# A change to a kernel

A Trainium2 kernel in Tile. Each change is traced through the code before it is run; then its result is given, and at the end why.

## The inputs

From the reference program:

~~~python
D_MODEL = 1024
BATCH = 1
SEQ = 256
DEPTH = 1
PLE_DIM = 256
EPS = 1e-6
ROPE_THETA = 10000.0
MOBA_HEADS = 8
MOBA_HEAD_DIM = 64
MOBA_BLOCK = 256
MOBA_TOPK = 3
MOBA_Q_CHUNK = 16
MOBA_WIDTH = MOBA_HEADS * MOBA_HEAD_DIM
MLA_HEADS = 8
MLA_Q_LORA = 256
MLA_KV_LORA = 128
MLA_NOPE_DIM = 64
MLA_ROPE_DIM = 32
MLA_V_DIM = 64
MLA_QK_DIM = MLA_NOPE_DIM + MLA_ROPE_DIM
MLA_WIDTH = MLA_HEADS * MLA_V_DIM
MLA_Q_BLOCK = 128
N_EXPERTS = 32
TOP_K = 4
D_EXPERT = 1024
SWIGLU_LIMIT = 7.0
SWIGLU_ALPHA = 1.702
EXPERT_ROW_BLOCK = 128
IN_SPLITS = (MOBA_WIDTH, MOBA_WIDTH, MOBA_WIDTH, MLA_Q_LORA, MLA_KV_LORA, MLA_ROPE_DIM, D_MODEL, D_MODEL)
D_IN = 3 * MOBA_WIDTH + MLA_Q_LORA + MLA_KV_LORA + MLA_ROPE_DIM + 2 * D_MODEL
DEPTH_2 = 2
CONV_WIDTH = D_MODEL // 2
CONV_HEADS = 8
CONV_K = 3
POOL_WIDTH = D_MODEL // 2
POOL_WINDOWS = (2, 4, 8, 16)
POOL_GROUPS = len(POOL_WINDOWS)
POOL_GROUP_DIM = POOL_WIDTH // POOL_GROUPS
MIX_WIDTH = CONV_WIDTH + POOL_WIDTH
def setup_inputs(seed=0):
    out = dict(first_inputs(seed))
    for name, value in second_inputs(seed + 1).items():
        if name != "x":
            out[name + "_2"] = value
    return out
def setup_inputs(seed=0):
    import zlib
    import numpy as np
    out = dict(_drawn_inputs(seed))
    spreads = {}
    factors = {'moba_q_norm': 3.107,
     'moba_k_norm': 3.696,
     'mla_q_lat_norm': 6.933,
     'mla_kv_lat_norm': 4.156,
     'mla_q_norm': 2.918,
     'mla_k_norm': 4.051,
     'b_gate_up': 7.992,
     'b_down': 8.0,
     'g_ple': 39.664,
     'b_ada_2': 3.136,
     'g_post_2': 4.135}
    for name, (base, spread) in spreads.items():
        noise = np.random.default_rng([zlib.crc32(name.encode()), seed]).standard_normal(out[name].shape)
        drawn = base * np.exp(spread * noise) if base else spread * noise
        out[name] = __import__('jax').numpy.asarray(drawn.astype(out[name].dtype))
    for name, factor in factors.items():
        out[name] = (out[name] * factor).astype(out[name].dtype)
    return out
~~~

## The kernel

This version passes the check below. Parts that the changes do not touch are left out, as marked.

~~~python
from contextlib import ExitStack, nullcontext
import numpy as np
import concourse.bass as bass
import concourse.tile as tile
from concourse import mybir
from concourse.bass import ds
from concourse._compat import with_exitstack
F32 = mybir.dt.float32
FR = mybir.dt.float32r
BF = mybir.dt.bfloat16
I32 = mybir.dt.int32
U32 = mybir.dt.uint32
AF = mybir.ActivationFunctionType
OP = mybir.AluOpType
AX = mybir.AxisListType.X
S, D, P = 256, 1024, 128
NT, KD = S // P, D // P
H, HD, NOPE, ROPE, QK = 8, 64, 64, 32, 96
NE, DE, TOPK = 32, 1024, 4
SL = 64
NFL = NE * 3
NLIST = 16
EPS = 1e-6
NEG = -1e30
WINDOWS = (2, 4, 8, 16)
C_ID, C_TRI, C_IO, C_E, C_P = 0, 128, 256, 384, 416
C_CA, C_SA, C_CB, C_SB, C_PI, C_MASK, C_FS, C_J = 424, 488, 552, 584, 616, 680, 808, 904
C_FC = 920
C_N = 922
COLS = (("g_mix", 8), ("c_2", 8), ("mla_q_lat_norm", 2), ("mla_kv_lat_norm", 1), ("g_ffn", 8), ("g_ple", 8),
# ... lines 31 to 35 left out
V_N = _n
ROWS = (("moba_q_norm", HD), ("moba_k_norm", HD), ("mla_q_norm", QK), ("mla_k_norm", QK), ("b_router", NE))
# ... lines 38 to 41 left out
R_N = _n
def constants():
# ... lines 44 to 47 left out
    c[:, C_IO:C_IO + P] = np.tile(np.arange(SL), 2)
# ... lines 49 to 60 left out
    c[:NFL, C_FC] = np.tile(np.arange(NE), 3)
# ... lines 62 to 64 left out
    def by_part(n):
        if n == "g_rows":
            return inp["g_ffn"].reshape(2, P, 4).transpose(1, 2, 0).reshape(P, KD)
        v = inp[n].reshape(-1)
        if v.size == QK:
            v = np.concatenate([v[:NOPE], np.ones(P - NOPE, np.float32)])
        return v.reshape(-1, P).T
# ... lines 72 to 84 left out
def block_kernel(ctx: ExitStack, tc: tile.TileContext, a, out, dbg=None, ne=NE):
    nc = tc.nc
    dbg = dbg or {}
    perm = ctx.enter_context(tc.tile_pool(name="perm", bufs=1))
    work = ctx.enter_context(tc.tile_pool(name="work", bufs=2))
    psum = ctx.enter_context(tc.tile_pool(name="psum", bufs=5, space=bass.MemoryType.PSUM))
    phase, early = {}, {}
    def bank():
        return psum.tile([P, 512], F32, name="bank", tag="bank", bufs=4)
    def bulk():
        return psum.tile([P, 512], F32, name="bulk", tag="bulk", bufs=3)
    def spare():
        return psum.tile([P, 512], F32, name="spare", tag="spare", bufs=1)
    def slot(tag, n=2048, dt=F32):
        return phase["pool"].tile([P, n], dt, name=tag, tag=tag, bufs=1)
    def pair(at=None):
        if at is not None:
            return at if isinstance(at, list) else (at[:, 0:1024], at[:, 1024:2048])
        if early.get("pair"):
            return early["pair"].pop(0)
        return [phase["pool"].tile([P, 1024], FR, name=n, tag=n, bufs=phase["pairs"]) for n in ("hi", "lo")]
    def raw_slot(n=1024):
        if early.get("raw"):
            return early["raw"].pop(0)
        return phase["pool"].tile([P, 1024], F32, name="raw", tag="raw", bufs=phase["raws"])
    def ada_slot(dt=F32):
        if early.get("adr"):
            return early["adr"].pop(0)
        return phase["pool"].tile([P, 1024], dt, name="adr", tag="adr", bufs=3)
    def mid(shape, dt=F32):
        return work.tile(shape, dt, name="mid", tag="mid", bufs=8)
    def small(shape, dt=F32):
        return work.tile(shape, dt, name="small", tag="small", bufs=4)
    def tiny(shape, name, dt=F32):
        return work.tile(shape, dt, name=name, tag="tiny", bufs=14)
    def show(name, ap):
        if name in dbg:
            nc.sync.dma_start(dbg[name], ap.bitcast(F32) if ap.dtype == FR else ap)
    def mm(o, l, r, start, stop):
        nc.tensor.matmul(o, l, r, start=start, stop=stop)
    def mm3(o, l, r, start, stop):
        mm(o, l[0], r[0], start, False)
        mm(o, l[0], r[1], False, False)
        mm(o, l[1], r[0], False, stop)
    def split(raw, dst, eng=None):
        nc.scalar.copy(dst[0], raw)
        n = raw.shape[-1]
        w = n if eng is None or len(raw.shape) > 2 else min(n, 512)
        for c0 in range(0, n, w):
            cs = slice(c0, min(n, c0 + w))
            (eng or nc.vector).tensor_sub(dst[1][..., cs], raw[..., cs], dst[0][..., cs].bitcast(F32))
    def load(src, cn, size=2048, at=None):
        nk = src.shape[0] // P
        kn = min(nk, size // cn)
        parts = {}
        def piece(i):
            if i not in parts:
                raw = (at[i % len(at)] if at else raw_slot())[:, :kn * cn].rearrange("p (k n) -> p k n", k=kn)
                nc.sync.dma_start(raw, src[i * kn * P:(i + 1) * kn * P].rearrange("(k p) n -> p k n", p=P))
                parts[i] = raw
            return parts[i]
        for i in range(nk // kn if not at else min(len(at), nk // kn)):
            piece(i)
        return lambda k, c0, c1: piece(k // kn)[:, k % kn, c0:c1]
    def load_rows(src, cn, r, room, lazy=False):
        blocks = src.rearrange("(b p r) n -> b p r n", p=P, r=r)
        parts, come = {}, {}
        def fetch(raw, rows, b, j):
            raw = raw.rearrange("p (r n) -> p r n", n=cn)
            for o in range(0, raw.shape[1], rows):
                nc.sync.dma_start(raw[:, o:o + rows], blocks[b, :, j + o:j + o + rows])
            for o in range(raw.shape[1]):
                parts[b, j + o] = raw[:, o]
# ... lines 158 to 166 left out
        def get(b, j, c0, c1):
            if (b, j) not in parts:
                fetch(*come[b, j])
            return parts[b, j][:, c0:c1]
        return get
    def load_split(src, cn, order=None, room=(), eng=None, gains=None, later=None, raws=None):
        nk = src.shape[0] // P
        kn = min(nk, 1024 // cn)
        parts, room = {}, dict(room)
        for i in order or range(nk // kn):
# ... lines 177 to 181 left out
            if gains:
                g = vc(gains, i)
                nc.scalar.activation(dst[0], raw, AF.Copy, scale=g)
                later.append((nc.vector.scalar_tensor_tensor, dst[1], raw, g, dst[0].bitcast(F32), OP.mult, OP.subtract))
            else:
                split(raw, dst, eng[i] if isinstance(eng, list) else eng)
            parts[i] = [v.rearrange("p (k n) -> p k n", k=kn) for v in dst]
        return lambda k, c0, c1: tuple(v[:, k % kn, c0:c1] for v in parts[k // kn])
    X = perm.tile([P, NT, D], F32, name="X")
    XS = perm.tile([P, NT, D], F32, name="XS", tag="XS")
    bgu = perm.tile([P, 2 * DE], F32, name="bgu", tag="bg")
    p1 = tc.tile_pool(name="p1", bufs=1, reuse_waits="tile")
    phase.update(pool=p1.__enter__(), raws=5, pairs=6)
    tiles = {"adr": [ada_slot() for _ in range(3)]}
# ... lines 196 to 198 left out
    SG = [slot(s).rearrange("p (m n) -> p m n", m=8) for s in ("s6", "s7")]
    tiles["pair"] = [pair() for _ in range(6)]
    hh, hl = [slot(s, dt=FR).rearrange("p (k n) -> p k n", k=KD) for s in ("s0", "s1")]
    tiles["raw"].append(tiles["adr"].pop())
    early.update(tiles)
    VC = perm.tile([P, V_N], F32, name="VC")
    nc.scalar.dma_start(VC, a["cols"])
    w_in = a["w_in"][0]
    def vc(name, k=0, n=1):
        return VC[:, VCOL[name] + k:VCOL[name] + k + n]
    def bcol(name, k, n, w):
        return vc(name, k, n).unsqueeze(2).to_broadcast([P, n, w])
    def load_x(k0, n, room=None):
        raw = ada_slot()[:, :n * S] if room is None else room
        raw = raw.rearrange("p (k n) -> p k n", k=n)
        nc.sync.dma_start(raw, a["xT"][:, k0:k0 + n])
        for i in range(n):
            k, g = k0 + i, vc("g_mix", k0 + i)
            nc.scalar.activation(hh[:, k], raw[:, i], AF.Copy, scale=g)
            nc.vector.scalar_tensor_tensor(hl[:, k], raw[:, i], g, hh[:, k].bitcast(F32), op0=OP.mult, op1=OP.subtract)
    mhalf = perm.tile([P, 16], F32, name="mhalf")
# ... lines 220 to 222 left out
    def load_lat(k0, n):
        w = load_split(w_in[k0 * P:(k0 + n) * P, 1536:1952], 416)
        w_lat.update({k0 + i: (w, i) for i in range(n)})
# ... lines 226 to 233 left out
    XB = bgu.rearrange("p (t d) -> p t d", t=NT)
    nc.sync.dma_start(XB, x_rows)
    w_first = load_split(w_in[:, 0:256], 256)
    cst = perm.tile([P, C_N], F32, name="cst")
    nc.sync.dma_start(cst, a["cst"])
    GB = perm.tile([P, R_N], F32, name="GB")
    nc.sync.dma_start(GB, a["rows"])
    ident = cst[:, C_ID:C_ID + P]
    ones = perm.tile([P, P], F32, name="ones")
    nc.gpsimd.memset(ones, 1.0)
    onesr = perm.tile([P, P], FR, name="onesr")
    nc.gpsimd.tensor_copy(onesr, ones)
    def mean_eps(ss, n, w, eng=None):
        m = tiny([P, w], "nm")
        (eng or nc.gpsimd).tensor_scalar(m, ss, 1.0 / n, EPS, op0=OP.mult, op1=OP.add)
        return m
    def root(m):
        r = tiny(list(m.shape), "nr")
        nc.gpsimd.tensor_tensor(r, m, mhalf[:, :m.shape[1]], op=OP.pow)
        return r
    def row_rstd(src, n=D):
        ss = tiny([P, 1], "ss")
        junk = mid([P, D], BF)
        nc.scalar.activation(junk[:, :n], src, AF.Square, accum_out=ss)
        return root(mean_eps(ss, n, 1))
    QK_A = bgu.rearrange("p (t i n) -> p t i n", t=NT, i=2)
    VA, VB = [vv[:, i:i + 1024].rearrange("p (t n) -> p t n", t=NT) for i in (0, 1024)]
    yraw = XS.rearrange("p t n -> p (t n)")
    LAT = yraw[:, 0:832].rearrange("p (t n) -> p t n", t=NT)
    cT = yraw[:, 832:832 + 768].rearrange("p (k n) -> p k n", k=3)
    def hcol(t):
        return lambda k: (hh[:, k, t * P:(t + 1) * P], hl[:, k, t * P:(t + 1) * P])
    pl = [bulk() for _ in range(NT)]
    for k in range(KD):
        for t in range(NT):
            mm3(pl[t][:, :416], hcol(t)(k), w_lat[k][0](w_lat[k][1], 0, 416), k == 0, k == KD - 1)
    RS = [row_rstd(XB[:, t]) for t in range(NT)]
    for t in range(NT):
        nc.scalar.activation(LAT[:, t], pl[t][:, :416], AF.Copy, scale=RS[t])
    cact = perm.tile([P, 8], F32, name="cact")
# ... lines 274 to 276 left out
    def proj_a(dst, c0, first=None):
        for o in (0, 256):
            w = first if first and o == 0 else load_split(w_in[:, c0 + o:c0 + o + 256], 256)
            pos = [bulk(), spare() if first and o == 0 else bulk()]
            for k in range(KD):
                for t in range(NT):
                    mm3(pos[t][:, :256], hcol(t)(k), w(k, 0, 256), k == 0, k == KD - 1)
            for t in range(NT):
                nc.scalar.activation(dst[:, t, o:o + 256], pos[t][:, :256], AF.Copy, scale=RS[t])
    identb = perm.tile([P, P], BF, name="identb")
    maskb = perm.tile([P, P], BF, name="maskb")
    nc.gpsimd.tensor_copy(identb, ident)
    nc.gpsimd.tensor_copy(maskb, cst[:, C_MASK:C_MASK + P])
    def tables(T, gname, off, half_, cc, cs):
        g = GB[:, RCOL[gname] + off:RCOL[gname] + off + 2 * half_]
        for t in range(NT):
            co, si = cst[:, cc + t * half_:cc + (t + 1) * half_], cst[:, cs + t * half_:cs + (t + 1) * half_]
            nc.gpsimd.tensor_mul(T[:, t, 0, :half_], g[:, :half_], co)
            nc.gpsimd.tensor_mul(T[:, t, 0, half_:], g[:, half_:], co)
            nc.gpsimd.tensor_mul(T[:, t, 1, :half_], g[:, half_:], si)
            nc.gpsimd.tensor_scalar(T[:, t, 1, :half_], T[:, t, 1, :half_], -1.0, None, op0=OP.mult)
            nc.gpsimd.tensor_mul(T[:, t, 1, half_:], g[:, :half_], si)
        return T
    TBR = perm.tile([P, 512], F32, name="TBR", tag="TB")
    TB = [tables(TBR[:, i * 128:(i + 1) * 128].rearrange("p (t i n) -> p t i n", t=NT, i=2), n, 64, 16, C_CB, C_SB)
# ... lines 302 to 304 left out
    SP_ = perm.tile([P, NT], F32, name="SP_")
    KR = perm.tile([P, NT, ROPE], F32, name="KR")
    QKB = [v.rearrange("p (i h n) -> p i h n", i=2, h=4) for v in (QKB0, X.rearrange("p t n -> p (t n)"))]
# ... lines 308 to 330 left out
    def rope(dst, src, T, half_, eng=None):
        nh = src.shape[1]
        s = mid([P, 512])[:, :nh * 2 * half_].rearrange("p (h d) -> p h d", h=nh)
        nc.vector.tensor_mul(s[:, :, :half_], src[:, :, half_:], T[:, 1, None, :half_].to_broadcast([P, nh, half_]))
        nc.vector.tensor_mul(s[:, :, half_:], src[:, :, :half_], T[:, 1, None, half_:].to_broadcast([P, nh, half_]))
        (eng or nc.vector).tensor_mul(dst, src, T[:, 0, None, :].to_broadcast([P, nh, 2 * half_]))
        nc.vector.tensor_add(dst, dst, s)
    def head_root(src, hd, extra=None):
        ss, d = tiny([P, H], "ssh"), src.shape[2]
        for h0 in (0, 4):
            sq = mid([P, 4, d])
            nc.scalar.activation(sq, src[:, h0:h0 + 4], AF.Square)
            nc.vector.reduce_sum(ss[:, h0:h0 + 4], sq, axis=AX)
        if extra is not None:
            nc.vector.tensor_scalar(ss, ss, extra, None, op0=OP.add)
        return root(mean_eps(ss, hd, H)).unsqueeze(2)
    roots_a, marks = [], []
    def heads_b(t):
        QR = SG[t].rearrange("p m n -> p (m n)")[:, :2 * H * QK].rearrange("p (i h d) -> p i h d", i=2, h=H)
# ... lines 350 to 376 left out
    RSB = TBR[:, 256:512]
    pb = bulk()
    for t in range(NT):
        dg = work.tile([P, P], F32, name="dg", tag="dg", bufs=2)
# ... lines 381 to 383 left out
    TA = perm.tile([P, NT, 2, 2, HD], F32, name="TA", tag="TA")
# ... lines 385 to 389 left out
    QT_A = qkT[:, :2048].rearrange("p (i k n) -> p i k n", i=2, k=4)
    def heads_a(t):
        h3 = [QK_A[:, t, i].rearrange("p (h d) -> p h d", h=H) for i in range(2)]
        rs = [head_root(h3[i], HD) for i in range(2)]
        roots_a.append(nc.cur_bb.bb.instructions[-1])
        for i in range(2):
            ro = mid([P, 512])
# ... lines 397 to 399 left out
            if i == 1:
                marks.append(nc.cur_bb.bb.instructions[-1])
            pt = bank()
            for k in range(4):
# ... lines 404 to 407 left out
    def scores(hp, q_of, k_of, scale):
# ... lines 409 to 426 left out
        for t in range(NT):
            for j in range(2):
                nc.scalar.activation(prs[t][:, j], prs[t][:, j], AF.Copy, scale=ri[:, t, j:j + 1])
        marks.append(nc.cur_bb.bb.instructions[-1])
        return prs
    def values(hp, prs, Vt, dst):
        PTs = []
        for j in range(2):
            PT = mid([P, 3, P])
            PTs.append(PT)
            pt = bank()
            nc.tensor.transpose(pt[:, :P], prs[0][:, j], ident)
# ... lines 439 to 441 left out
        py = bank()
# ... lines 443 to 450 left out
    def attention(q_of, k_of, scale, Vt, room):
        dst, prev = [u.rearrange("p (k n) -> p k n", k=4) for u in pair(room)], None
        for hp in range(4):
            prs = scores(hp, q_of, k_of, scale)
            if prev:
                values(*prev)
            prev = (hp, prs, Vt, dst)
        values(*prev)
        return dst
    proj_a(VA, 1024)
    YB = attention(lambda h, t: QKB[h // 4][:QK, 0, h % 4, t * P:(t + 1) * P],
                   lambda h, n: QKB[h // 4][:QK, 1, h % 4, 0:n], QK ** -0.5, VB,
                   perm.tile([P, NT * D], FR, name="YB", tag="XS"))
    def row64(T, h, n0, n1):
        return T[(h % 2) * 64:(h % 2) * 64 + 64, h // 2, n0:n1]
    YA = attention(lambda h, t: row64(QT_A[:, 0], h, t * P, (t + 1) * P),
                   lambda h, n: row64(QT_A[:, 1], h, 0, n), HD ** -0.5, VA, slot("s3", dt=FR))
    MODC = perm.tile([P, 2, 16], F32, name="MODC")
    def ada_acc(l, c, e):
        acc = work.tile([P, 512], F32, name="acc", tag="acc", bufs=2)
# ... lines 471 to 502 left out
    def ada_cols(l, c):
        acc, pa = ada_acc(l, c, nc.vector if l or c else nc.scalar), spare()
        for j in range(4):
            mm(pa[:, j:j + 1], acc[:, j * P:(j + 1) * P], ones[:, 0:1], True, True)
        nc.vector.tensor_add(MODC[:, l, c * 4:c * 4 + 4], pa[:, 0:4], vc("b_ada_2", l * 24 + c * 4, 4))
        if c == 3:
            nc.vector.scalar_tensor_tensor(MODC[:, l, 8:16], MODC[:, l, 8:16], 1.0, vc("g_pre_2", l * 8, 8),
                                           op0=OP.add, op1=OP.mult)
    for c in range(8):
        with tc.issue_after(roots_a[-1]) if c >= 2 else nullcontext():
            w = load_split(w_in[:, 1952 + c * 256:1952 + (c + 1) * 256], 256, eng=nc.gpsimd if c >= 2 else nc.vector)
        pos = [bulk() for _ in range(2)]
        for k in range(KD):
            for j in range(2):
                mm3(pos[j][:, :S], w(k, j * P, (j + 1) * P), (hh[:, k], hl[:, k]), k == 0, k == KD - 1)
        for j in range(2):
            nc.vector.tensor_mul(SG[c // 4][:, (c % 4) * 2 + j], pos[j][:, :S], RSB)
        with tc.issue_after(marks[c]):
            ada_cols(c // 4, c % 4)
    show("MODC", MODC)
    def branch_weights(n):
        ws = [load_split(a[n][0][:, c:c + 256], 256, eng=nc.gpsimd) for c in range(0, D, 256)]
        return lambda k, c0, c1: ws[c0 // 256](k, c0 % 256, c0 % 256 + c1 - c0)
    wbb = branch_weights("w_branch_b")
    wba = branch_weights("w_branch_a")
    for m in range(0, KD, 4):
        for v in SG:
            nc.scalar.activation(v[:, m:m + 4], v[:, m:m + 4], AF.Tanh, scale=0.5)
    mh, ml = [slot(s, dt=FR).rearrange("p (k n) -> p k n", k=KD) for s in ("s0", "s1")]
    for w, y, i in ((wbb, YB, 1), (wba, YA, 0)):
        for m in range(KD):
            pa = bulk()[:, :S]
            for k in range(4):
                mm3(pa, w(k, m * P, (m + 1) * P), (y[0][:, k], y[1][:, k]), k == 0, k == 3)
            nc.vector.scalar_tensor_tensor(SG[i][:, m], SG[i][:, m], 1.0, pa, op0=OP.add, op1=OP.mult)
            if i == 0:
                ta = small([P, S])
                nc.vector.tensor_add(ta, SG[0][:, m], SG[1][:, m])
                nc.scalar.copy(mh[:, m], ta)
                nc.gpsimd.tensor_sub(ml[:, m], ta, mh[:, m].bitcast(F32))
    nc.sync.dma_start(X, x_rows)
    XS = perm.tile([P, NT, D], F32, name="XS", tag="XS")
    yraw = XS.rearrange("p t n -> p (t n)")
    wo = load_split(a["w_out"][0], D, raws={7: lambda: yraw[:, :DE]},
                    eng=[nc.vector if k in (0, 3) else nc.gpsimd for k in range(KD)])
    wr = perm.tile([P, KD, NE], F32, name="wr")
    nc.sync.dma_start(wr, a["w_router"][0].rearrange("(k p) n -> p k n", p=P))
    nc.gpsimd.tensor_mul(wr, wr, bcol("g_ffn", 0, KD, NE))
    bg = perm.tile([P, 2 * DE], FR, name="BIAS", tag="bg")
    BIAS = bg[:, :DE]
    BD = [perm.tile([P, 512], F32, name="BD", tag="TA"), perm.tile([P, 512], F32, name="BD", tag="TB")]
    for h in range(2):
        nc.scalar.dma_start(BD[h][NE:2 * NE], a["b_down"][0, :, h * 512:(h + 1) * 512])
    ONE = bg[:, DE:DE + 2 * NE].rearrange("p (e h) -> p e h", h=2)
    sel = [bg[:, DE + 256 * (i + 1):DE + 256 * (i + 1) + P].rearrange("p (h n) -> p h n", h=2) for i in range(2)]
    for h in range(2):
        nc.gpsimd.tensor_add(ONE[:, :, h], ident[:, 2 * h * NE:(2 * h + 1) * NE], ident[:, (2 * h + 1) * NE:(2 * h + 2) * NE])
    nc.scalar.dma_start(yraw[:, DE:], a["bias"])
    nc.scalar.copy(BIAS, yraw[:, DE:])
    for q in (1, 3):
        rows = slice(q * NE, (q + 1) * NE)
        nc.vector.tensor_sub(BIAS[rows], yraw[rows, DE:], BIAS[rows].bitcast(F32))
    SW = perm.tile([P, NT, 2 * NE], F32, name="SW")
    SEL, W = SW[:, :, :NE], SW[:, :, NE:]
    RM = perm.tile([P, NT, NE], F32, name="RM")
    tri = cst[:, C_TRI:C_TRI + P]
    io64 = cst[:, C_IO:C_IO + SL]
    io64d = cst[:, C_IO:C_IO + P]
    def half_T(t, h):
        pt, XT = bank(), mid([P, 4, P])
        for k in range(4):
            nc.tensor.transpose(pt[:, k * P:(k + 1) * P], X[:, t, (h * 4 + k) * P:(h * 4 + k + 1) * P], ident)
        (nc.vector.tensor_copy if h else nc.scalar.copy)(XT, pt.rearrange("p (k n) -> p k n", k=4))
        return XT
    def logits(XT, h, pl):
        for k in range(4):
            mm(pl[:, :NE], XT[:, k], wr[:, h * 4 + k], h == 0 and k == 0, h == 1 and k == 3)
    def route(t, ss, pl):
        m = tiny([P, 1], "m2")
        nc.gpsimd.tensor_scalar(m, ss[:, 1:2], 1.0 / D, ss[:, 0:1], op0=OP.mult, op1=OP.add)
        r = root(m)
        lg = tiny([P, NE], "lg")
        nc.vector.scalar_tensor_tensor(lg, pl[:, :NE], r, GB[:, RCOL["b_router"]:RCOL["b_router"] + NE],
                                       op0=OP.mult, op1=OP.add)
        top, idx, ixf = tiny([P, 8], "top"), tiny([P, 8], "idx", U32), tiny([P, TOPK], "ixf")
        nc.vector.max(out=top, in_=lg)
        nc.vector.max_index(out=idx, in_max=top, in_values=lg)
        nc.vector.tensor_copy(ixf, idx[:, :TOPK])
        eq = small([P, TOPK, NE])
        nc.vector.tensor_tensor(eq, cst[:, None, C_E:C_E + NE].to_broadcast([P, TOPK, NE]),
                                ixf.unsqueeze(2).to_broadcast([P, TOPK, NE]), op=OP.is_equal)
        nc.vector.reduce_sum(SEL[:, t], eq.rearrange("p j e -> p e j"), axis=AX)
        pc = pl[:, P:]
        mm(pc[:, :NE], tri, SEL[:, t], True, t == 0)
        if t:
            mm(pc[:, :NE], ones, SEL[:, 0], False, True)
        R = tiny([P, NE], "R")
        nc.vector.scalar_tensor_tensor(R, pc[:, :NE], 1000.0, SEL[:, t], op0=OP.add, op1=OP.mult)
        nc.vector.tensor_scalar(RM[:, t], R, -1000.0, None, op0=OP.add)
        nc.vector.tensor_scalar(XS[:, t], X[:, t], r, None, op0=OP.mult)
        nm, ex, es, ei = tiny([P, 1], "nm"), tiny([P, TOPK], "ex"), tiny([P, 1], "es"), tiny([P, 1], "ei")
        nc.gpsimd.tensor_scalar(nm, top[:, 0:1], -1.0, None, op0=OP.mult)
        nc.scalar.activation(ex, top[:, :TOPK], AF.Exp, bias=nm, accum_out=es)
        nc.vector.reciprocal(ei, es)
        nc.gpsimd.tensor_scalar(ex, ex, ei, None, op0=OP.mult)
        nc.gpsimd.tensor_mul(eq, eq, ex.unsqueeze(2).to_broadcast([P, TOPK, NE]))
        nc.vector.reduce_sum(W[:, t], eq.rearrange("p j e -> p e j"), axis=AX)
    pos = [[bulk(), bulk()], [bulk(), spare()]]
    def out_product(k, t, h):
        mm3(pos[t][h], (mh[:, k, t * P:(t + 1) * P], ml[:, k, t * P:(t + 1) * P]), wo(k, h * 512, (h + 1) * 512),
            k == 0, k == KD - 1)
    for k in range(KD // 2):
        for t in range(NT):
            for h in range(2):
                out_product(k, t, h)
    rt = []
    for t in range(NT):
        ss, XTs = tiny([P, 2], "ssr"), []
        for h in range(2):
            for k in range(KD // 2, KD):
                out_product(k, t, h)
            xv = X[:, t, h * 512:(h + 1) * 512]
            nc.vector.scalar_tensor_tensor(xv, pos[t][h], 0.5, xv, op0=OP.mult, op1=OP.add)
            nc.scalar.activation(mid([P, 512], BF), xv, AF.Square, accum_out=ss[:, h:h + 1])
            if h == 0:
                nc.gpsimd.tensor_scalar(ss[:, 0:1], ss[:, 0:1], 1.0 / D, EPS, op0=OP.mult, op1=OP.add)
            XTs.append(half_T(t, h))
            if t == 0:
                pl = pl if h else bulk()
                logits(XTs[h], h, pl)
        if t:
            route(0, *rt)
            pl = bulk()
            for h in range(2):
                logits(XTs[h], h, pl)
            route(1, ss, pl)
        rt = (ss, pl)
    show("x1", X)
    show("W", W)
    show("RM", RM)
    LST = perm.tile([P, 2, NLIST], F32, name="LST")
    LSI = perm.tile([P, NLIST + 1], I32, name="LSI")
    def further_list():
        pc = bank()
        for t in range(NT):
            mm(pc[:, :NE], ones, SEL[:, t], t == 0, t == NT - 1)
        cnt = tiny([P, NE], "cnt")
        nc.vector.tensor_copy(cnt, pc[:, :NE])
        flag = small([P, 3, NE])
        nc.vector.tensor_tensor(flag, cnt[:, None, :].to_broadcast([P, 3, NE]),
                                cst[:, C_FS:C_FS + NFL].rearrange("p (s e) -> p s e", s=3), op=OP.is_gt)
        fl = flag.rearrange("p s e -> p (s e)")
        pt = bank()
        nc.tensor.transpose(pt[:NFL, :P], fl, ident)
        flT = small([P, P])
        nc.vector.tensor_copy(flT[:NFL], pt[:NFL, :P])
        pp = bank()
        mm(pp[:NFL, 0:1], cst[:NFL, C_TRI:C_TRI + NFL], flT[:NFL, 0:1], True, True)
        mm(pp[:, 128:129], flT[:NFL], ones[:NFL, 0:1], True, True)
        pos, oh = tiny([P, 1], "pos"), tiny([P, NLIST], "oh")
        nc.vector.scalar_tensor_tensor(pos[:NFL], pp[:NFL, 0:1], 1.0, flT[:NFL, 0:1], op0=OP.add, op1=OP.mult)
        nc.vector.tensor_scalar(pos[:NFL], pos[:NFL], -1.0, None, op0=OP.add)
        nc.vector.tensor_scalar(oh[:NFL], cst[:NFL, C_J:C_J + NLIST], pos[:NFL], None, op0=OP.is_equal)
        pl = bank()
        for i in range(2):
            mm(pl[:, i * NLIST:(i + 1) * NLIST], cst[:NFL, C_FC + i:C_FC + i + 1].to_broadcast([NFL, P]), oh[:NFL], True, True)
        nc.vector.tensor_copy(LST, pl[:, :2 * NLIST].rearrange("p (i n) -> p i n", i=2))
        nc.vector.tensor_copy(LSI[:, :NLIST], pl[:, :NLIST])
        nc.vector.tensor_copy(LSI[:, NLIST:NLIST + 1], pp[:, 128:129])
    def down_biases():
        WT = small([P, NT, P])
        for t in range(NT):
            pt = bank()
            nc.tensor.transpose(pt[:2 * NE, :P], SW[:, t], ident)
            nc.vector.tensor_copy(WT[NE:2 * NE, t], pt[NE:2 * NE, :P])
            for h in range(2):
                pb = bank()
                mm(pb, WT[NE:2 * NE, t], BD[h][NE:2 * NE], True, True)
                xv = X[:, t, h * 512:(h + 1) * 512]
                nc.vector.tensor_add(xv, xv, pb)
    def places(ow, t, q):
        return ow[:, t, 0::3] if q == 0 else ow[:, t, 1:3]
    def gather(rank, wgt, q, ow):
        OH = work.tile([P, NT, SL], F32, name="OH", tag="OH", bufs=2)
        pX = bulk()
        for t in range(NT):
            nc.vector.tensor_scalar(OH[:, t], io64, rank(t), None, op0=OP.is_equal)
        for t in range(NT):
            for g in range(2):
                mm(pX[g * SL:(g + 1) * SL], OH[:, t], XS[:, t, g * 512:(g + 1) * 512], t == 0, t == NT - 1)
        XT = mid([P, 512])
        nc.scalar.copy(XT, pX)
        pt = bulk()
        for c in range(4):
            nc.tensor.transpose(pt[:, c * P:(c + 1) * P], XT[:, c::4], ident)
        XG = mid([P, 4, 2, SL])
        nc.vector.tensor_mul(XG.rearrange("p c g n -> p (c g) n"), pt.rearrange("p (k n) -> p k n", k=KD),
                             bcol("g_rows", 0, KD, SL))
        for t in range(NT):
            nc.vector.tensor_scalar(places(ow, t, q), io64d.rearrange("p (i n) -> p i n", i=2), rank(t), wgt(t),
                                    op0=OP.is_equal, op1=OP.mult)
        return XG
    def turn(ow):
        pT = bank()
        for i in range(2):
            for t in range(NT):
                nc.tensor.transpose(pT[:, (i * NT + t) * P:(i * NT + t + 1) * P],
                                    ow[:, t, 2 * i:2 * i + 2].rearrange("p c n -> p (c n)"), ident)
        OT, ws = mid([P, 2, S], FR), tiny([P, 2], "ws")
        p3_ = pT.rearrange("p (i n) -> p i n", i=2)
        nc.vector.tensor_scalar(OT, p3_, 0.0, None, op0=OP.is_gt)
        nc.vector.reduce_sum(ws, p3_, axis=AX)
        return OT, ws
    late = []
    def weights(gu_src, dn_src, room, lazy=False):
        return load_rows(gu_src, 2 * DE, 4, room, lazy), load_rows(dn_src, D, 8, lambda b: room(2), lazy)
    def expert(XG, q, biassel, gu, dn, Y, between):
        pG, pU = bank(), bank()
        for i, pb in enumerate((pG, pU)):
            mm(pb, biassel, BIAS[:, i * 512:(i + 1) * 512], True, False)
        for k in range(KD):
            b, j = k // 4, k % 4
            for i, pb in enumerate((pG, pU)):
                w = gu(b, j, i * DE, (i + 1) * DE).rearrange("p (n h j) -> p n h j", h=2, j=4)
                for h in range(2):
                    mm(pb[h * SL:(h + 1) * SL], XG[:, j, b], w[:, :, h], False, k == KD - 1)
        gu_end = nc.cur_bb.bb.instructions[-1]
        g_, u, sg = mid([P, 512]), mid([P, 512]), mid([P, 512])
        nc.vector.tensor_scalar(g_, pG, 7.0, None, op0=OP.min)
        nc.vector.tensor_scalar(u, pU, 7.0, -7.0, op0=OP.min, op1=OP.max)
        nc.scalar.activation(sg, g_, AF.Sigmoid, scale=1.702)
        nc.vector.scalar_tensor_tensor(u, u, 1.0, g_, op0=OP.add, op1=OP.mult)
        nc.vector.tensor_mul(u, u, sg)
        with tc.issue_after(gu_end):
            while late:
                late.pop()()
            OT, ws = between()
        ph = bank()
        for c in range(4):
            nc.tensor.transpose(ph[:, c * P:(c + 1) * P], u[:, c::4], ident)
        hT = mid([P, 4, P])
        nc.scalar.copy(hT, ph.rearrange("p (c n) -> p c n", c=4))
        py = bank()
        for j in range(8):
            for g in range(2):
                h = g ^ q
                mm(py[g * SL:(g + 1) * SL], hT[:, j % 4, (j // 4) * SL:(j // 4 + 1) * SL],
                   dn(0, j, h * 512, (h + 1) * 512), j == 0, j == 7)
        for g in range(2):
            h, sl = g ^ q, slice(g * SL, (g + 1) * SL)
            nc.scalar.activation(Y[sl, 0, h], py[sl], AF.Copy, scale=ws[sl, h:h + 1])
            nc.vector.scalar_tensor_tensor(Y[sl, 1, h], py[sl], ws[sl, h:h + 1], Y[sl, 0, h].bitcast(F32),
                                           op0=OP.mult, op1=OP.subtract)
        return OT, ws
    def combine(OT, Y, alone=False):
        for t in range(NT):
            for h in range(2):
                pc, sl = bulk(), slice(h * SL, (h + 1) * SL) if alone else slice(0, P)
                for i in range(2):
                    mm(pc, OT[sl, h, t * P:(t + 1) * P], Y[sl, i, h], i == 0, i == 1)
                xv = X[:, t, h * 512:(h + 1) * 512]
                nc.vector.tensor_add(xv, xv, pc)
    def ow_tile():
        return outs.tile([P, NT, 4, SL], F32, name="OW", tag="OW", bufs=2)
    def y_tile():
        return outs.tile([P, 2, 2, 512], FR, name="Y", tag="Y", bufs=1)
    def rank_of(e):
        return lambda t: RM[:, t, e:e + 1], lambda t: W[:, t, e:e + 1]
    pair_ = {}
    def static_expert(e, XG):
        q, nxt = e % 2, []
        def between():
            if e + 1 < ne:
                if q:
                    pair_["next"] = ow_tile()
                nxt.append(gather(*rank_of(e + 1), 1 - q, pair_["next" if q else "ow"]))
            return (pair_["OT"], pair_["ws"]) if q else turn(pair_["ow"])
        if q == 0:
            pair_["Y"] = y_tile()
        bs = sel[e % 2]
        nc.gpsimd.tensor_copy(bs, ONE[:, e, :, None].bitcast(F32).to_broadcast([P, 2, SL]))
        gu, dn = weights(a["w_gate_up"][0, e], a["w_down"][0, e], ring_room(e))
        pair_["OT"], pair_["ws"] = expert(XG, q, bs.rearrange("p h n -> p (h n)"), gu, dn, pair_["Y"], between)
        if q:
            OT, Y = pair_["OT"], pair_["Y"]
            if e + 1 < ne:
                late.append(lambda: combine(OT, Y))
                pair_["ow"] = pair_["next"]
            else:
                combine(OT, Y)
        return nxt[0] if nxt else None
    def further_block(j):
        ej = nc.sync.value_load(LSI[0:1, ds(j, 1)], min_val=0, max_val=NE - 1)
        es = work.tile([P, 4], F32, name="esel", bufs=1)
        nc.vector.tensor_copy(es[:, 0:1], LST[:, 0, ds(j, 1)])
        nc.vector.tensor_copy(es[:, 1:2], LST[:, 1, ds(j, 1)])
        eqe = work.tile([P, NE], F32, name="eqe", bufs=1)
        nc.vector.tensor_scalar(eqe, cst[:, C_E:C_E + NE], es[:, 0:1], None, op0=OP.is_equal)
        rw = work.tile([P, 2, NT], F32, name="rw", bufs=1)
        pick = work.tile([P, 2, NT, NE], F32, name="pick", bufs=1)
        for i, src in enumerate((RM, W)):
            nc.vector.tensor_mul(pick[:, i], src, eqe[:, None, :].to_broadcast([P, NT, NE]))
            nc.vector.reduce_sum(rw[:, i], pick[:, i], axis=AX)
        nc.vector.tensor_scalar(rw[:, 0], rw[:, 0], es[:, 1:2], None, op0=OP.subtract)
        nc.vector.tensor_mul(pick[:, 0], ONE.bitcast(F32).rearrange("p e h -> p h e"),
                             eqe[:, None, :].to_broadcast([P, 2, NE]))
        nc.vector.reduce_sum(es[:, 2:4], pick[:, 0], axis=AX)
        bs = sel[0]
        nc.vector.tensor_copy(bs, es[:, 2:4, None].to_broadcast([P, 2, SL]))
        ow, Y = ow_far, Y_far
        XG = gather(lambda t: rw[:, 0, t:t + 1], lambda t: rw[:, 1, t:t + 1], 0, ow)
        gu, dn = weights(a["w_gate_up"][0, ds(ej, 1)].rearrange("o d n -> (o d) n"),
                         a["w_down"][0, ds(ej, 1)].rearrange("o d n -> (o d) n"),
                         lambda b: [(further[i % 2][:, :2048], 1 if b < 2 else 2) for i in range(4)], lazy=True)
        OT, _ = expert(XG, 0, bs.rearrange("p h n -> p (h n)"), gu, dn, Y, lambda: turn(ow))
        combine(OT, Y, alone=True)
    p1.__exit__(None, None, None)
    outs_ = tc.tile_pool(name="outs", bufs=1, reuse_waits="tile")
    outs = outs_.__enter__()
    pair_["ow"] = ow_tile()
    ring = {}
    def ring_of(n, size):
        if ring:
            ring["pool"].__exit__(None, None, None)
        ring["pool"] = tc.tile_pool(name=f"ring{n}", bufs=1, reuse_waits="tile")
        ring.update(tiles=ring["pool"].__enter__(), n=n, size=size, next=0)
    def ring_tile():
        ring["next"] += 1
        return ring["tiles"].tile([P, ring["size"]], F32, name="raw2", tag=f"raw2_{(ring['next'] - 1) % ring['n']}")
    def ring_room(e):
        def room(b):
            rows = 8192 // (D if b == 2 else 2 * DE)
            if e < 2:
                return [(ring_tile(), rows // 2) for _ in range(2)]
            return [(ring_tile(), rows // 4 if e == ne - 1 and b else rows)]
        return room
    ready = gather(*rank_of(0), 0, pair_["ow"])
    for e in range(ne):
        if e == 0:
            ring_of(8, 4096)
        elif e == 2:
            ring_of(4, 8192)
        if e == max(ne - 2, 0):
            pr = ring_tile()
            wpp, pT_ = load(a["w_ple_proj"][0], D, at=[pr[:, :2048]]), pr[:, 2048:2560].rearrange("p (k n) -> p k n", k=2)
            nc.sync.dma_start(pT_, a["pT"])
        ready = static_expert(e, ready)
        if e == max(ne - 2, 0):
            PP = [[perm.tile([P, 512], F32, name="PP", tag=n) for n in ("TA", "TB")],
                  [work.tile([P, 512], F32, name="PP", tag="acc", bufs=2) for _ in range(2)]]
            for t in range(NT):
                for h in range(2):
                    po = spare()
                    for k in range(2):
                        mm(po, pT_[:, k, t * P:(t + 1) * P], wpp(k, h * 512, (h + 1) * 512), k == 0, k == 1)
                    nc.scalar.copy(PP[t][h], po)
        if e == min(18, ne - 1):
            down_biases()
        if e == min(22, ne - 2):
            further_list()
    ring["pool"].__exit__(None, None, None)
    outs_.__exit__(None, None, None)
    p3 = tc.tile_pool(name="p3", bufs=1, reuse_waits="tile")
    phase.update(pool=p3.__enter__(), raws=5, pairs=6)
    N_PUW = 4 * (16 + S) + 4 * S
    room = [slot("se", dt=FR), slot("Yh", dt=FR)]
    further = [slot("sd")]
    tiles = {"raw": [raw_slot() for _ in range(5)], "adr": []}
    tiles["raw"] += [ada_slot() for _ in range(3)]
    further.append(slot("sc", N_PUW))
    tiles["pair"] = [pair() for _ in range(6)]
    early.update(tiles)
    Y_far = slot("Yl", dt=FR).rearrange("p (i h n) -> p i h n", i=2, h=2)
    ow_far = slot("sb")[:, :NT * 4 * SL].rearrange("p (t c n) -> p t c n", t=NT, c=4)
    lows = []
    wg = load_split(a["w_ple_gate"][0], D, room=enumerate(room), gains="g_ple", later=lows)
    n = nc.values_load(LSI[0:1, NLIST:NLIST + 1], min_val=0, max_val=NLIST)
    with tc.If(n > 0):
        with tc.For_i(0, n, 1) as j:
            further_block(j)
    show("LSI", LSI)
    show("x2", X)
    wp = XS[:, :, 512:]
    for l in range(2):
        nc.sync.dma_start(wp[:, l].rearrange("p (g n) -> p g n", g=4), a["w_pool_2"][l].rearrange("g c d -> c g d"))
    def wide(s, dt=FR):
        return slot(s, N_PUW if s in ("sa", "sc") else 2048, dt)
    def h_pair(*ss):
        return [wide(s)[:, :2048].rearrange("p (k n) -> p k n", k=KD) for s in ss]
    def split_T(t, dst, src, scale_of=None, bias_of=None):
        ts = slice(t * P, (t + 1) * P)
        for k0 in (0, 4):
            pt = bank()
            p = pt.rearrange("p (k n) -> p k n", k=4)
            for k in range(4):
                nc.tensor.transpose(p[:, k], src(k0 + k), ident)
            turned = nc.cur_bb.bb.instructions[-1]
            hi, lo = [d[:, k0:k0 + 4, ts] for d in dst]
            if scale_of is None:
                nc.scalar.copy(hi, p)
                nc.vector.tensor_sub(lo, p, hi.bitcast(F32))
                continue
            v = mid([P, 4, P])
            for k in range(4):
                sc, bi = scale_of(k0 + k), bias_of(k0 + k)
                if k0:
                    nc.vector.tensor_scalar(v[:, k], p[:, k], sc, bi, op0=OP.mult, op1=OP.add)
                else:
                    nc.scalar.activation(v[:, k], p[:, k], AF.Identity, scale=sc, bias=bi)
            nc.scalar.copy(hi, v)
            nc.vector.tensor_sub(lo, v, hi.bitcast(F32))
        return turned
    def products(ks, f, turned, late, free=None, behind=None):
        rounds = [(k, h) for k in ks[:4] for h in range(2)] + [(k, h) for h in range(2) for k in ks[4:]]
        n = len(rounds) if free is None else free
        for k, h in rounds[:min(n, len(rounds) - late)]:
            f(k, h)
        if behind is not None:
            with tc.issue_after(behind):
                for k, h in rounds[n:-late]:
                    f(k, h)
        with tc.issue_after(turned):
            for k, h in rounds[-late:]:
                f(k, h)
    h3 = h_pair("sa", "sb")
    rs3 = []
    def low(i):
        f, lo, raw, g, hi, o0, o1 = lows[i]
        if i < 2:
            nc.gpsimd.tensor_scalar(raw, raw, g, None, op0=OP.mult)
            for c in (0, 512):
                nc.gpsimd.tensor_sub(lo[:, c:c + 512], raw[:, c:c + 512], hi[:, c:c + 512])
        else:
            f(lo, raw, g, hi, op0=o0, op1=o1)
    for i in range(4):
        low(i)
    for t in range(NT):
        split_T(t, h3, lambda k: X[:, t, k * P:(k + 1) * P])
        if t == 0:
            for i in range(4, 8):
                low(i)
        rs3.append(row_rstd(X[:, t]))
    def sum_sq(t, ss):
        return lambda h: nc.scalar.activation(mid([P, 512], BF), X[:, t, h * 512:(h + 1) * 512], AF.Square,
                                              accum_out=ss[:, h:h + 1])
    roots, halved, summed = [], [], []
    def normed(l, t, ss, hm):
        summed.append(nc.cur_bb.bb.instructions[-1])
        m, m2 = mean_eps(ss[:, 0:1], D, 1), tiny([P, 1], "m2")
        nc.gpsimd.tensor_scalar(m2, ss[:, 1:2], 1.0 / D, m, op0=OP.mult, op1=OP.add)
        r = root(m2)
        roots.append(nc.cur_bb.bb.instructions[-1])
        xs = []
        for c0 in (0, 512):
            xs.append(mid([P, 512]))
            nc.vector.tensor_scalar(xs[-1], X[:, t, c0:c0 + 512], r, None, op0=OP.mult)
        turned = split_T(t, hm, lambda k: xs[k // 4][:, (k % 4) * P:(k % 4 + 1) * P], lambda k: MODC[:, l, 8 + k:9 + k],
                         lambda k: MODC[:, l, k:k + 1])
        halved.append(nc.cur_bb.bb.instructions[-1])
        return turned
    def gates_of(l):
        room = [[(0, perm.tile([P, 2048], FR, name="more", tag="bg")), (1, [ada_slot(FR) for _ in range(2)])], [], []]
        return [load_split(a["w_in_2"][l][:, c0:c0 + 256], 256, room=room[i], eng=nc.vector if i else nc.gpsimd)
                for i, c0 in enumerate((3 * 512, 3 * 512 + 256, 5 * 512))]
    hm = h_pair("sc", "sd")
    for t in range(NT):
        ss = tiny([P, 2], "ssx")
        sq = sum_sq(t, ss)
        pos, ks = [bulk(), spare() if t else bulk()], (2, 3, 4, 5, 6, 7, 0, 1)
        def ple(k, h):
            mm3(pos[h], tuple(v[:, k, t * P:(t + 1) * P] for v in h3), wg(k, h * 512, (h + 1) * 512), k == ks[0], k == ks[-1])
        if t:
            products(ks, ple, turned, 1, 4, t0_end)
            wgs = gates_of(0)
        else:
            for k, h in [(k, h) for k in ks for h in range(2)]:
                ple(k, h)
            t0_end = nc.cur_bb.bb.instructions[-1]
        for h in range(2):
            hs, po = slice(h * 512, (h + 1) * 512), pos[h]
            sg = mid([P, 512])
            nc.scalar.activation(sg, po, AF.Sigmoid, scale=rs3[t])
            nc.vector.tensor_mul(sg, sg, PP[t][h])
            nc.vector.tensor_add(X[:, t, hs], X[:, t, hs], sg)
            sq(h)
        turned = normed(0, t, ss, hm)
    show("x3", X)
    for l in range(2):
        wi = a["w_in_2"][l]
        s_pu, s_post, s_y = (("sa", "sb", "se"), ("sc", "sd", "sb"))[l]
        G, GP = XS[:, :, :512], perm.tile([P, NT, 256], F32, name="GP", tag="TA")
        for t in range(NT):
            for dst, ws in ((G[:, t], wgs[:2]), (GP[:, t], wgs[2:])):
                n = 256 * len(ws)
                po, sg = bulk()[:, :n], mid([P, n])
                with tc.issue_after(turned) if t == 0 and len(ws) == 1 else nullcontext():
                    for o, w in enumerate(ws):
                        for k in range(KD):
                            mm3(po[:, o * 256:(o + 1) * 256], tuple(v[:, k, t * P:(t + 1) * P] for v in hm), w(k, 0, 256),
                                k == 0, k == KD - 1)
                nc.scalar.activation(sg, po, AF.Sigmoid)
                nc.vector.tensor_mul(dst, sg, po)
        def gate(dst, g, j):
            pt = bank()[:, :S]
            for t in range(NT):
                nc.tensor.transpose(pt[:, t * P:(t + 1) * P], g[:, t, j * P:(j + 1) * P], ident)
            nc.vector.tensor_mul(dst, dst, pt)
        def project(part, js=(0, 2), first=None):
            for j in js:
                c0 = part * 512 + j * P
                w = first if first and j == js[0] else load_split(wi[:, c0:c0 + 256], 256)
                pos = [bulk() for _ in range(2)]
                for k in range(KD):
                    for i in range(2):
                        mm3(pos[i][:, :S], w(k, i * P, (i + 1) * P), (hm[0][:, k], hm[1][:, k]), k == 0, k == KD - 1)
                for i in range(2):
                    yield j + i, pos[i][:, :S]
        def wcv(i, j):
            return vc("w_conv_2", l * 12 + i * 4 + j)
        PUW = wide(s_pu, F32)
        PU = PUW[:, :4 * (16 + S)].rearrange("p (j n) -> p j n", j=4)
        PW = PUW[:, 4 * (16 + S):].rearrange("p (j n) -> p j n", j=4)
        nc.gpsimd.memset(PU[:, :, :16], 0.0)
# ... lines 1026 to 1039 left out
        Y = slot(s_y).rearrange("p (k n) -> p k n", k=KD)
        Yh, Yl = [slot(s, dt=FR).rearrange("p (k n) -> p k n", k=KD) for s in ("Yh", "Yl")]
        sgs = []
        for j, po in project(5, (2,)):
            sgs.append(small([P, S]))
            nc.scalar.activation(sgs[-1], po, AF.Sigmoid)
            nc.vector.tensor_mul(sgs[-1], sgs[-1], po)
# ... lines 1047 to 1055 left out
        CU = PU[:, :, 16:]
# ... lines 1057 to 1071 left out
        GATE = post[:, 1]
# ... lines 1073 to 1085 left out
        for t in range(NT):
# ... lines 1087 to 1089 left out
            def project_out(k, h):
                mm3(pos[h], (Yh[:, k, t * P:(t + 1) * P], Yl[:, k, t * P:(t + 1) * P]), wo(k, h * 512, (h + 1) * 512),
                    k == ks[0], k == ks[-1])
# ... lines 1093 to 1099 left out
            for h in range(2):
                nc.scalar.activation(mid([P, 512], BF), pos[h], AF.Square, accum_out=ss[:, h:h + 1])
                yg.append(mid([P, 512]))
                nc.vector.tensor_mul(yg[h], pos[h], GATE[:, h * 512:(h + 1) * 512])
            m, m2 = mean_eps(ss[:, 0:1], D, 1), tiny([P, 1], "m2")
# ... lines 1105 to 1120 left out
_INS = ["x", "w_in", "w_uq", "w_ukv", "w_branch_a", "w_branch_b", "w_out", "w_router", "w_gate_up", "b_gate_up",
        "w_down", "b_down", "w_ple_gate", "w_ple_proj", "w_ada_2", "w_in_2", "w_pool_2", "w_out_2"]
def kernel(**inputs):
# ... lines 1124 to 1130 left out
    for name, v in given.items():
        arrays[f"in_{name}_dram"] = v
        args[name] = nc.dram_tensor(f"in_{name}_dram", v.shape, mybir.dt.from_np(v.dtype), kind="ExternalInput").ap()
    out = nc.dram_tensor("out_0_dram", (1, S, D), F32, kind="ExternalOutput").ap()
# ... lines 1135 to 1139 left out
~~~

## The check

Each version is built for the chip and then run in the instruction-level simulator with its race detector on. The run must end, and the outputs must be finite and agree with the reference within bounds. A version can fail by a data race, a semaphore race, a deadlock, NaN or inf, wrong values, a read of memory that it has not written, or a refusal by the build. The simulator fills memory that was never written with NaN and refuses most reads of bytes that still belong to an earlier tile. Tile gives a tile its slot at its first write; tiles of one tag take their slots in the order in which the code first writes them, while other ready work may be reordered; a deadlock over slots is found when the kernel is built. The race detector takes semaphore waits and drains, with what follows from them, as order. Queue order serves between TensorE's matmuls and transposes, except in the row-tile case below; on another engine it does not order a compute instruction's write after an earlier compute instruction's read, whatever the distance. It also counts as data races, when nothing orders them, two engines on one PSUM bank and 32-partition quadrant, reads included; two matmuls from different row tiles of one tiling mode into one bank and quadrant; and two Pool instructions in which different Q7 cores both read or both write the same 16 partitions, the cores being counted from each operand's start partition. A wait on an engine's compute instruction covers its earlier compute instructions. Most reads of SBUF or PSUM bytes last written under another tensor's name are refused, padding included.

## Change 1, to the kernel above

~~~diff
--- before.py
+++ after.py
@@ -842,12 +842,12 @@
             ring_of(8, 4096)
         elif e == 2:
             ring_of(4, 8192)
-        if e == max(ne - 2, 0):
+        if e == max(ne - 4, 0):
             pr = ring_tile()
             wpp, pT_ = load(a["w_ple_proj"][0], D, at=[pr[:, :2048]]), pr[:, 2048:2560].rearrange("p (k n) -> p k n", k=2)
             nc.sync.dma_start(pT_, a["pT"])
         ready = static_expert(e, ready)
-        if e == max(ne - 2, 0):
+        if e == max(ne - 4, 0):
             PP = [[perm.tile([P, 512], F32, name="PP", tag=n) for n in ("TA", "TB")],
                   [work.tile([P, 512], F32, name="PP", tag="acc", bufs=2) for _ in range(2)]]
             for t in range(NT):
~~~

### Trace

1. The hunks, in diff order.
   - Hunk line 1: the load of `w_ple_proj` and `pT` into one `ring_tile()` moves from the trip `e == max(ne - 2, 0)` to `e == max(ne - 4, 0)`. With `ne=NE=32` that is 30 to 28. It touches ring tags `raw2_0..3` and the sync queue.
   - Hunk line 2: the `PP` block (perm tags `TA`, `TB`; work tag `acc`; PSUM tag `spare`; ScalarE copies) moves to after `static_expert(28)`.

2. Ring slots.
   - `ring_of(4, 8192)` at e=2 sets `next=0`. Each expert takes three tiles: `room(0)`, `room(1)` and `room(2)`, one each for e >= 2.
   - Trips 2 to 27 take 26*3 = 78 tiles, numbers 0 to 77. `pr` is number 78, tag 78%4 = 2.
   - Expert 28 takes tags 3, 0, 1; 29 takes 2, 3, 0; 30 takes 1, 2, 3; 31 takes 0, 1, 2.
   - Before the change `pr` was number 84, tag 0, with 30 on 1, 2, 3 and 31 on 0, 1, 2. The last two experts keep the same tags.

3. Can the slot of `pr` deadlock?
   - Its predecessor on tag 2 is number 74, the down tile of expert 26. That tile's last reader is the `dn` matmul inside `expert` for e=26, which depends on nothing from trip 28.
   - Its successor on tag 2 is number 79, the first gate tile of expert 29. It waits for the PP matmuls, and the code writes those after `static_expert(28)` and before `static_expert(29)`.
   - Those matmuls need `pT_`, `wpp` and a `spare` bank. None depends on expert 29, so there is no cycle.
   - `static_expert(28)` gathers for expert 29 in `between()`, but `gather` reads XS, RM and W, not expert 29's weights. Closed.

4. Does the load fit its tile?
   - `load(..., D, at=[pr[:, :2048]])` has nk = 256/128 = 2 and kn = min(2, 2048//1024) = 2, so one piece fills columns 0 to 2047.
   - `pT_` is 2048:2560 as [128, 2, 256]. The PP matmuls read `pT_[:, k, t * P:(t + 1) * P]` and `wpp(k, ...)`, all written.
   - Columns 2560 to 8191 of `pr` are never read under that name. Tile 79 then gets 8192//2048 = 4 rows of 2048, the whole slot. The quarter pieces, `rows // 4 if e == ne - 1 and b`, still apply only at e=31. The `load_rows` internals are partly left out; its arguments are unchanged.

5. Is `BD` still live when `PP` takes tags `TA` and `TB`?
   - `down_biases()` runs at `e == min(18, ne - 1)` = 18 and holds the only BD reads, `BD[h][NE:2 * NE]`. Trip 28 is ten trips later.
   - `RSB` is a view of `TBR` (tag TB), last read in the SG gates before BD was allocated.
   - Code order on each tag remains BD, then PP, then (for TA) `GP` in the layers. The ScalarE write of PP waits for the TensorE readers through Tile's tracking. The gap shrinks from twelve trips to ten, and no reader lies inside it.

6. Tag `acc`, two buffers.
   - Its earlier use is `ada_acc`, whose body is partly left out. Its printed calls come from `ada_cols`, before the router.
   - The two `PP` tiles for t=1 fill both buffers from trip 28 to the PLE loop. No printed line in trips 28 to 31 or in `further_block` allocates `acc`; those use `OH`, `esel`, `eqe`, `rw`, `pick`, `mid` and `tiny`. Nothing can be starved.

7. PSUM and parity.
   - `spare()` is one bank, and inside the expert loop only PP allocates it. Four successive groups rotate through it, each copied by `nc.scalar.copy(PP[t][h], po)` before the next begins, as tile reuse requires.
   - Each group starts with k==0 and stops with k==1, so the has_written bits start clear, as the Trainium skill's PSUM page asks.
   - Trip 28 is even, as 30 was. `pair_` holds OT, ws and an open Y, and PP reads none of them. `late` was emptied inside `expert`. `combine` for the pair (28, 29) is appended at 29 and popped at 30, unchanged.

8. Engine neighbours.
   - The PP copies on ScalarE now sit between the Y activations of expert 28 and the work of expert 29. They read PSUM and write fp32 SBUF, which is legal. The matmuls take F32 stationary and moving operands from SBUF at partition 0, one row-tile mode.
   - The two added DMAs on sync come ahead of expert 28's loads. Their writes reach readers through Tile's completion waits, so queue order is not relied on.

9. Values and space. PP is the product of two inputs, so it does not depend on the trip. PP is read only at `nc.vector.tensor_mul(sg, sg, PP[t][h])`. Pools and tag sizes are unchanged.

10. Weighing. The riskiest new access is expert 29's load over `pr` on tag 2. It is closed by the PP matmuls being written before `static_expert(29)`. The reuse of TA/TB is closed by `down_biases` at trip 18. No fault follows from the printed lines, so a pass is forecast.

Verdict before the run: it passes the check (chance of passing: 95 in 100).

### Result

The version passed the check.

## Why change 1 passed

A near version deadlocked:

~~~text
DeadlockException: Deadlock detected!
Tile raw2_5995 (needed by I-5996, InstDMACopy from kernel.py::155) is waiting for a slot of tag 'raw2_2' of pool 'ring4' (bufs=1); all of that tag's slots are held by raw2_5847.
Tile spare_5982 (needed by I-5983, InstMatmult from kernel.py::124) is waiting for a slot of tag 'spare' (without tag= or offset=, a tile's tag is its name) of pool 'psum' (bufs=1); all of that tag's slots are held by spare_5978.
Tile PP_5974 (needed by I-5981, InstTensorCopy from kernel.py::860) is waiting for a slot of tag 'TA' of pool 'perm' (bufs=1); all of that tag's slots are held by BD_2426.
[cut]
~~~

From that version to this one:

~~~diff
--- before.py
+++ after.py
@@ -670,7 +670,7 @@
         nc.vector.tensor_copy(LSI[:, :NLIST], pl[:, :NLIST])
         nc.vector.tensor_copy(LSI[:, NLIST:NLIST + 1], pp[:, 128:129])
-    def down_biases(ts):
+    def down_biases():
         WT = small([P, NT, P])
-        for t in ts:
+        for t in range(NT):
             pt = bank()
             nc.tensor.transpose(pt[:2 * NE, :P], SW[:, t], ident)
@@ -772,6 +772,4 @@
     def static_expert(e, XG):
         q, nxt = e % 2, []
-        if e == ne - 1:
-            late.append(lambda: down_biases((1,)))
         def between():
             if e + 1 < ne:
@@ -859,6 +857,6 @@
                         mm(po, pT_[:, k, t * P:(t + 1) * P], wpp(k, h * 512, (h + 1) * 512), k == 0, k == 1)
                     nc.scalar.copy(PP[t][h], po)
-        if e == min(18, ne - 2):
-            down_biases((0,))
+        if e == min(18, ne - 1):
+            down_biases()
         if e == min(22, ne - 2):
             further_list()
~~~

The place where the move could most easily break is tag `TA` and tag `TB` of `perm`, one slot each. They hold `BD` until its last reader, and `PP` takes them after `static_expert(28)`. All reads of `BD` are in `down_biases()`, called at `if e == min(18, ne - 1)`, trip 18, with `for t in range(NT)`. Both row tiles are therefore done ten trips before the first `nc.scalar.copy(PP[t][h], po)`.

The near version split that call. `down_biases((0,))` stayed at trip 18, but `late.append(lambda: down_biases((1,)))` ran only at `e == ne - 1`, trip 31. Its matmuls read `BD` after PP's write in code order.

The message shows the chain. `PP_5974` waits for `TA`, held by `BD_2426`. `spare_5982` waits for `spare_5978`, likely because its copy into PP is blocked. `raw2_5995` waits for `raw2_5847` on `raw2_2`. That is likely `pr`, number 78 of the ring, whose remaining PP matmuls need `spare`. The tile waiting would be number 82, expert 29's first, so trip 31 and the last `BD` read are never reached.

The deciding rule, from the message and the check's text, is that a slot is freed only after its tile's last reader, and one tag's tiles are first written in code order.

On a chip. No chip run of this version is shown, and a pass in the simulator leaves that open.

The trace in hindsight. The forecast was right. Step 5 decided it, by placing the only `BD` reads at trip 18 and `PP` at trip 28.

Step 3 is false in "Its successor on tag 2 is number 79": 79%4 = 3, which is expert 28's first tile. The successor is number 82, expert 29's first, as step 2's own tags imply. Step 4 repeats it in "Tile 79 then gets 8192//2048 = 4 rows": the tile that reuses the slot of `pr` is 82, with the same 4 rows. The conclusion of step 3 stands.

Step 10 names the ring slot as riskiest and the tags `TA`/`TB` second. Steps 4 and 6 touch left-out lines (`load_rows`, `ada_acc`); the pass settles both doubts for this build.

To carry over. When a block that takes over a single-slot tag moves earlier in an unrolled loop, find every reader of the tag's previous tile, deferred closures such as those in `late` included, and check that the last one is written before the new tile's first write.
